# A change to a kernel

A Trainium2 kernel in raw Bass. Each change is traced through the code before it is run; then its result is given, and at the end why.

## The inputs

From the reference program:

~~~python
D_MODEL = 1024
BATCH = 1
SEQ = 512
DEPTH = 2
N_A_LAYERS = DEPTH // 2
N_B_LAYERS = DEPTH - N_A_LAYERS
CHUNK = 128
GMLP_WIDTH = 2 * D_MODEL
GMLP_GROUPS = 16
GMLP_GROUP_DIM = GMLP_WIDTH // GMLP_GROUPS
N_HEADS = 16
HEAD_DIM = D_MODEL // N_HEADS
Q_BLOCK = 128
FFN_HIDDEN = -(-8 * D_MODEL // (3 * 256)) * 256
EPS = 1e-6
DEPTH_2 = 1
D_PLE = 256
M_HEADS = 4
M_QK = 128
M_V = 256
M_WIDTH = M_HEADS * M_V
M_CHUNK = 64
CONV_W = 4
A_HEADS = 8
A_DH = 64
A_WIDTH = A_HEADS * A_DH
IDX_HEADS = 8
IDX_DH = 64
TOPK_MAX = 256
REL_BUCKETS = 32
REL_MAX_DIST = 128
D_MIX = M_WIDTH + A_WIDTH
PROJ_SIZES = [
    M_HEADS * M_QK,
    M_HEADS * M_QK,
    M_WIDTH,
    M_WIDTH,
    M_WIDTH,
    2 * M_HEADS,
    A_WIDTH,
    A_WIDTH,
    A_WIDTH,
    A_WIDTH,
    IDX_HEADS * IDX_DH,
    IDX_DH,
    IDX_HEADS,
]
PROJ_TOTAL = int(sum(PROJ_SIZES))
SPLIT_POINTS = [int(v) for v in np.cumsum(PROJ_SIZES)[:-1]]
_drawn_inputs = setup_inputs
def setup_inputs(seed=0):
    out = dict(first_inputs(seed))
    for name, value in second_inputs(seed + 1).items():
        if name != "x":
            out[name + "_2"] = value
    return out
def setup_inputs(seed=0):
    import zlib
    import numpy as np
    out = dict(_drawn_inputs(seed))
    spreads = {}
    factors = {'pre_mix_g': 2.991,
     'post_ffn_g': 2.735,
     'a_b_in': 8.0,
     'a_ln_g': 8.0,
     'a_ln_b': 48.082,
     'kv_ada_b': 7.92,
     'kv_norm_g': 3.852,
     'k_norm_g': 8.0,
     'b_q_norm_g': 6.575,
     'rel_bias_2': 3.218,
     'm_norm_2': 3.551}
    for name, (base, spread) in spreads.items():
        noise = np.random.default_rng([zlib.crc32(name.encode()), seed]).standard_normal(out[name].shape)
        drawn = base * np.exp(spread * noise) if base else spread * noise
        out[name] = __import__('jax').numpy.asarray(drawn.astype(out[name].dtype))
    for name, factor in factors.items():
        out[name] = (out[name] * factor).astype(out[name].dtype)
    return out
~~~

## The kernel

This version passes the check below. Parts that the changes do not touch are left out, as marked.

~~~python
from contextlib import ExitStack
import numpy as np
import concourse.bass as bass
from concourse import mybir
from concourse.alu_op_type import AluOpType as ALU
F32 = mybir.dt.float32
F32R = mybir.dt.float32r
ACT = mybir.ActivationFunctionType
ds = bass.ds
P = 128
T = 512
NB = T // P
D = 1024
DC = D // P
# ... lines 15 to 18 left out
NH, DH = 16, 64
MH, MQK, MV = 4, 128, 256
AH = 8
IH = 8
# ... lines 23 to 26 left out
TAKEN = -3e38
COLS = 256
KU = 4
RING = 4
REL_BUCKETS, REL_MAX_DIST = 32, 128
ADA_PE = 2
ADA_SETUP = 8
ADA_PAIRS = ADA_SETUP - 2
ADA_WIDE = 1024
# ... lines 36 to 42 stand in the diff
REL_COPIES = 32
O_MQ, O_MV, O_MO, O_MZ = 0, 1024, 2048, 3072
O_IF, O_AQ, O_AV, O_AZ, O_IXQ, O_IXK, O_IXW = 4096, 4104, 5128, 5640, 6152, 6664, 6728
def distance_buckets():
    dist = np.maximum(T - 1 - np.arange(UROW), 0)
    exact = REL_BUCKETS // 2
    ratio = np.maximum(dist, 1).astype(np.float32) / np.float32(exact)
    scale = np.float32(np.log(REL_MAX_DIST / exact))
    large = exact + (np.log(ratio) / scale * np.float32(REL_BUCKETS - exact)).astype(np.int32)
    bucket = np.where(dist < exact, dist, np.minimum(large, REL_BUCKETS - 1))
    return (bucket[None, :] == np.arange(REL_BUCKETS)[:, None]).astype(np.float32)
class Stage:
    def __init__(self, name, iters, kchunks, reader, token_major=False, second=None, wide=False):
# ... lines 56 to 62 left out
        self.groups = 2 * iters
# ... lines 64 to 78 left out
        s.unit0, s.group0, s.read0 = unit, group, count[s.reader]
# ... lines 80 to 84 left out
def build_program(nc, io):
    S = number_stages()
    ctx = ExitStack()
    with ctx:
        def sem(name):
            return ctx.enter_context(nc.semaphore(name))
        base = 16512
        cursor = [base]
        def place(name, shape, dt=F32, at=None):
            size = int(np.prod(shape[1:])) * 4
            if at is None:
                at = cursor[0]
                cursor[0] += (size + 31) // 32 * 32
            return nc.alloc_sbuf_tensor_at(name, shape, dt, offset=at)
        K = 1024
# ... lines 100 to 131 left out
        sq_at = cursor[0]
        sq = place("sq", [P, 2, T])
        ada_wide = place("ada_wide", [P, ADA_WIDE], at=cursor[0])
        inv_diag = place("inv_diag", [P, NB, P])
        gate_row = place("gate_row", [P, T])
        tmp = place("tmp", [P, 4, T])
        ada_acc = place("ada_acc", [P, 2, COLS])
        iw = place("iw", [P, NB, IH])
# ... lines 140 to 145 left out
        negmax = place("negmax", [P, 2, NB])
# ... lines 147 to 149 left out
        ph = cursor[0]
# ... lines 151 to 166 left out
        rows = place("rows", [P, 3, P], at=ph + 80 * K)
        c_row = place("c_row", [DC, P], at=ph + 81 * K + K // 2)
        act_hi = place("act_hi", [P, FC, T], F32R, at=ph)
        act_lo = place("act_lo", [P, FC, T], F32R, at=ph + 44 * K)
        xs_down = place("xs_down", [P, NB, D], at=ph + 16 * K)
        k_fox = place("k_fox", [P, DC, T], at=ph)
        q_fox = place("q_fox", [P, DC, T], at=ph + 16 * K)
        v_fox = place("v_fox", [P, NB, D], at=ph + 32 * K)
        gate = place("gate", [P, DC, T], at=ph + 48 * K)
# ... lines 176 to 182 stand in the diff
        gl_f = place("gl_f", [16, 5, T], at=ph + 83 * K)
        wf_raw = place("wf_raw", [P, DC, P], at=ph + 68 * K)
        wf_lo = place("wf_lo", [P, DC, P], F32R, at=ph + 68 * K)
        wf_hi = place("wf_hi", [P, DC, P], F32R, at=ph + 72 * K)
        og_hi = place("og_hi", [P, DC, T], F32R, at=ph)
        og_lo = place("og_lo", [P, DC, T], F32R, at=ph + 16 * K)
# ... lines 189 to 194 left out
        ixq = place("ixq", [P, 4, T], at=ph + 34 * K)
        ixk = place("ixk", [P, T], at=ph + 42 * K)
        aq = place("aq", [P, 4, T], at=ph + 50 * K)
        ak = place("ak", [P, 4, T], at=ph + 58 * K)
        av = place("av", [P, NB, AH * 64], at=ph + 66 * K)
# ... lines 200 to 205 left out
        xw_lo = place("xw_lo", [P, DC, XW], F32R, at=ph)
        xw_hi = place("xw_hi", [P, DC, XW], F32R, at=ph + 87 * K)
        xpad = place("xpad", [P, 2, 516], at=ph + 87 * K + 4608)
        m_e = place("m_e", [P, 1280], at=ph + 92 * K)
        m_s = place("m_s", [P, 2, 1280], at=h_at + 5 * K + K // 2)
        hm = place("hm", [P, NB, MH * MV], at=h_at + 16 * K)
# ... lines 212 to 218 stand in the diff
        mix_lo = place("mix_lo", [P, 12, T], F32R, at=ph + 50 * K)
        pt_hi = place("pt_hi", [P, 2, T], F32R, at=ph + 24 * K)
        pt_lo = place("pt_lo", [P, 2, T], F32R, at=ph + 28 * K)
        row_u = place("row_u", [AH, UROW], at=ph + 92 * K)
        one_hot = place("one_hot", [REL_BUCKETS, UROW], at=ph + 44 * K)
        acc = ctx.enter_context(nc.psum_tensor("acc", [P, 2, 2, T], F32))
        ms = ctx.enter_context(nc.psum_tensor("ms", [P, T], F32))
        ada_ps = ctx.enter_context(nc.psum_tensor("ada_ps", [P, T], F32))
        aux = ctx.enter_context(nc.psum_tensor("aux", [P, 2, T], F32))
# ... lines 228 to 231 left out
        acc_read = {"act": sem("acc_read_act"), "dve": sem("acc_read_dve")}
# ... lines 233 to 253 left out
        kq_ready, sw_zero, sw_split_hi, sw_split, f_ps, f_read = (sem(n) for n in (
            "kq_ready", "sw_zero", "sw_split_hi", "sw_split", "f_ps", "f_read"))
        ls_abs, ls_log, fox_d_ready, og_ps = (sem(n) for n in (
            "ls_abs", "ls_log", "fox_d_ready", "og_ps"))
        xw_ps, xw_read, iw_ps, ix_ps, ix_relu, ix_added = (sem(n) for n in (
            "xw_ps", "xw_read", "iw_ps", "ix_ps", "ix_relu", "ix_added"))
# ... lines 260 to 263 left out
            "row_u_ready", "dmask_ready", "mz_ready", "ogate_ready", "fg_ready", "em_ready"))
        mt_ps, mt_ready, mk_scaled, gb_ps, gb_ready, qk_ps = (sem(n) for n in (
            "mt_ps", "mt_ready", "mk_scaled", "gb_ps", "gb_ready", "qk_ps"))
        m_e_ready, m_s_ready, num_ps, r_ready, hm_sq, hm_ready = (sem(n) for n in (
            "m_e_ready", "m_s_ready", "num_ps", "r_ready", "hm_sq", "hm_ready"))
        mix_t, p_t, bdiag_ready, gain_ps, out_ready, hm_std, hm_scaled, diag_ready, ada_first_ps, v_norm_act, ln_ready, gain_ready = (sem(n) for n in (
# ... lines 270 to 279 stand in the diff
                for i in range(first, n):
                    body(i)
            else:
                with eng.Fori(first, n) as i:
                    body(i)
        def unit_no(st, i, j, x):
# ... lines 286 to 300 left out
        def columns(w, c0, step):
# ... lines 302 to 357 left out
        def load_stage(sp, name, ada=None, unroll=False, skip=0):
# ... lines 359 to 368 left out
            first = (skip + 1) // 2
            if unroll or st.iters - first <= 1 or st.per_body % RING:
                for i in range(first, st.iters):
                    body(i)
            else:
                with sp.Fori(first, st.iters) as i:
# ... lines 375 to 377 left out
        def done(st, i, j):
            return unit_no(st, i, j, len(st.units[j]) - 1) + 1 + RING
        def bank(b):
            return acc[:, b // 2, b % 2, :]
        OUT_BANKS = [[bank(0), bank(1), bank(2), bank(3)], [aux[:, 0, :], aux[:, 1, :], ms[:], ada_ps[:]]]
# ... lines 383 to 388 stand in the diff
            return bank(at)[:, T - width:T] if s == NB - 1 else bank(at)[:, 0:width]
        XG_BANKS = [ms[:], ada_ps[:]]
        WIDTH = [P * (b + 1) for b in range(NB)]
# ... lines 392 to 404 stand in the diff
                for e in range(2):
                    sp.wait_ge(a["mb_ready"], 2 * i + e + 1)
                    for rows, ap in source(2 * i + e):
                        sp.dma_start(a["rb"][rows, e, :], ap).then_inc(a["rb_in"][e], 16)
            times(sp, a["pairs"], body, unroll=a["toeplitz"])
        def attention_pool(pool, a):
            pool.nop().then_inc(a["mb_ready"], 2)
            def body(i):
# ... lines 413 to 419 stand in the diff
                        lo = (NB - 1 - b) * P if a["toeplitz"] else 0
# ... lines 421 to 493 stand in the diff
                            last = pe.transpose(out[:, c:c + P], a["p"][:, e, OFF[b] + s * P:OFF[b] + (s + 1) * P], ident[:])
                            c += P
                    last.then_inc(a["t_ps"], 1)
            def values(h):
                pe.wait_ge(a["pt_act"], h + 2)
                pe.wait_ge(a["pt_dve"], 2 * h + 4)
                pe.wait_ge(a["o_read"], h + 2)
# ... lines 501 to 536 stand in the diff
                for n, s in ((0, 0), (2, 2)):
                    dve.wait_ge(a["t_ps"], 3 * h + 7 + n)
                    dve.tensor_copy(a["pT"][:, PT_OFF[s]:PT_OFF[s] + TW[s]], T_BANKS[n][0][:, 0:TW[s]]).then_inc(a["pt_dve"], 1)
                dve.reciprocal(rowinv[:, e, :], rowsum[:, e, :]).then_inc(a["sum_read"], 1)
                dve.drain()
            def outputs(h, e):
                dve.wait_ge(a["o_ps"], h + 2)
# ... lines 544 to 557 stand in the diff
                outputs(n - 1, 1)
            attention_loop(dve, a, first, step, last)
        def lead(eng, name, split, epilogue, following, unroll=False, started=False):
            st = S[name]
            def body(i):
                if not (started and isinstance(i, int) and i == 0):
# ... lines 564 to 567 left out
            first = 1 if started and st.iters > 1 else 0
            if first:
                body(0)
            times(eng, st.iters - 1, body, unroll or st.per_body % RING != 0, first)
# ... lines 572 to 574 left out
            if following:
                split(eng, S[following], 0, 0, slice(0, 2) if S[following].wide else slice(None))
# ... lines 577 to 585 left out
        def split_hi(act, st, i, j, units=slice(None)):
            for x, (_, nk) in list(enumerate(st.units[j]))[units]:
                s = slot_of(st, i, j, x)
                act.wait_ge(landed[s], landed_value(st, i, j, x))
                part = slice(0, KU if st.wide else nk)
                act.activation(w_hi[:, s, part, :], raw[:, s, part, :], ACT.Copy).then_inc(w_split_hi, 1)
        def split_lo(eng, st, i, j, units=slice(None)):
            for x, (_, nk) in list(enumerate(st.units[j]))[units]:
                s = slot_of(st, i, j, x)
                eng.wait_ge(w_split_hi, unit_no(st, i, j, x) + 1)
                part = slice(0, KU if st.wide else nk)
# ... lines 597 to 611 left out
        def _(sp):
# ... lines 613 to 657 left out
            sp.dma_start(wf_raw[:, :, 0:NH], io["kv_w"][:, 2 * D:2 * D + NH].rearrange("(k p) n -> p k n", p=P)).then_inc(wf_in, 16)
# ... lines 659 to 683 left out
            sp.wait_ge(rel_u_out, 16 * AH)
# ... lines 685 to 690 left out
            sp.wait_ge(dx["lg_ready"], 4 * AH + 8)
# ... lines 692 to 700 left out
        def _(act):
# ... lines 702 to 746 left out
            def feature_block(name, b, col, shift, keep):
# ... lines 748 to 754 left out
                for k in range(4):
                    f = 4 + k
                    act.activation(feature_home(b, c, 1)[:, k * P:(k + 1) * P], src[:, k * P:(k + 1) * P], ACT.Identity if shift is not None else ACT.Copy,
                                   bias=shift[:, f:f + 1] if shift is not None else 0.0, scale=col[:, f:f + 1])
# ... lines 759 to 792 left out
            def squares_of_group(src, g):
                for b in range(NB):
                    act.activation(junk[:, b * COLS:(b + 1) * COLS], src[:, b, :], ACT.Square, accum_out=square_sum[:, g, b:b + 1])
                    if b % 2:
                        act.drain()
                        act.nop().then_inc(sq_ready, 1)
            def deviation(n):
                act.wait_ge(sum_ready, n + 1)
                act.activation(small[:, 0:NB], square_sum[:, 4, :], ACT.Sqrt, bias=eps[:], scale=1.0 / D).then_inc(std_ready, 1)
            def hi_chunks(name, n, hi, k0=0, free=None):
                for k in range(k0, k0 + n):
# ... lines 804 to 807 left out
                    act.activation(hi[:, k, :], tmp[:, c % 4, :], ACT.Copy).then_inc(h_hi, 1)
# ... lines 809 to 811 left out
            act.activation(small[:, 0:NB], square_sum[:, 4, :], ACT.Sqrt, bias=eps[:], scale=1.0 / D).then_inc(std_ready, 1)
            for k in range(DC):
                act.wait_ge(xt_ps, k + 1)
                act.activation(x_first[:, k, :], XT_BANKS[k % len(XT_BANKS)], ACT.Copy).then_inc(kept_ready, 1)
            split_hi(act, S["mlp_v"], 0, 0)
            hi_chunks("h0", DC, hh)
            def epi_v(st, i, j):
                act.wait_ge(v_added, 2 * i + j + 1)
                part = v[:, :, ds(COLS * (2 * i + j), COLS)]
                act.activation(part, part, ACT.Gelu_apprx_tanh).then_inc(v_gelu, 1)
# ... lines 822 to 825 left out
            act.activation(small[:, 0:NB], moments[:, :, 1], ACT.Sqrt, bias=eps[:]).then_inc(ln_std, 1)
            act.wait_ge(ln_ready, 1)
            for g in range(0, GC, V_PART):
                for b in range(NB // 2, NB):
                    part = v[:, b, g * P:(g + V_PART) * P]
                    act.activation(part, part, ACT.Identity, bias=ln_shift[:, b:b + 1], scale=small[:, 4 + b:5 + b]).then_inc(v_norm_act, 1)
            def epi_u(st, i, j):
# ... lines 833 to 837 left out
                ins.then_inc(acc_read["act"], 1)
# ... lines 839 to 845 left out
            def gu_epilogue(st, i, j):
                wait_sums(act, st, i, j)
                act.wait_ge(acc_read["dve"], st.read0 + 2 * i + j + 1)
                act.activation(tmp[:, j, :], sums(j)[:, 0, :], ACT.Silu).then_inc(sg_ready, 1)
            lead(act, "gu0", split_hi, gu_epilogue, "down0", started=True)
            output_stage(1, "down0", "k", "hkv", 2, xs_down, scol, mod[:, 48:56], True)
            def head_norm_epilogue(dst, c0):
                def epi(st, i, j):
# ... lines 854 to 860 left out
                    act.activation(dst[:, t:t + 2, :], sums(j), ACT.Copy).then_inc(acc_read["act"], 1)
# ... lines 862 to 864 left out
            def head_deviation(c):
                for m in range(2):
# ... lines 867 to 869 left out
                    act.activation(tmp[:, m, :], aux[:, m, :], ACT.Sqrt, bias=eps[:], scale=1.0 / DH).then_inc(hstd, 1)
            lead(act, "k", split_hi, head_norm_epilogue(k_fox, 0), "v", unroll=True, started=True)
            act.wait_ge(wf_in, 16)
            act.activation(wf_hi[:], wf_raw[:], ACT.Copy).then_inc(sw_split_hi, 1)
            def tokens_epilogue(dst):
                def epi(st, i, j):
                    wait_sums(act, st, i, j)
                    c = COLS * (2 * i + j)
                    act.activation(dst[:, :, c:c + COLS], sums_tok(j), ACT.Copy).then_inc(acc_read["act"], 1)
                return epi
            def log_sigmoid(ab, n):
# ... lines 881 to 883 left out
                act.activation(ab, ab, ACT.Ln, bias=1.0).then_inc(ls_log, 1)
# ... lines 885 to 893 left out
            def func_epilogue(dst, func):
                def epi(st, i, j):
                    wait_sums(act, st, i, j)
                    t = 4 * i + 2 * j
                    act.activation(dst[:, t:t + 2, :], sums(j), func).then_inc(acc_read["act"], 1)
# ... lines 899 to 903 left out
            lead(act, "gate", split_hi, gate_epilogue, "fox_out", unroll=True)
            split_hi(act, S["fox_out"], 0, 0, slice(2, 4))
            act.wait_ge(kq_ready, 16)
            attention_act(act, fx)
# ... lines 908 to 910 left out
            output_stage(3, "down1", "ixq", "h4", 2, xs_down, par_b[:, 72:80])
            def scaled_epilogue(dst, scale):
                def epi(st, i, j):
                    wait_sums(act, st, i, j)
                    t = 4 * i + 2 * j
                    act.activation(dst[:, t:t + 2, :], sums(j), ACT.Copy, scale=scale).then_inc(acc_read["act"], 1)
                return epi
            def ixq_epilogue(st, i, j):
                scaled_epilogue(ixq, 64.0 ** -0.5)(st, i, j)
                if j == 0:
                    act.wait_ge(xw_in, 16 * 5)
                    act.activation(xw_hi[:], xw_raw[:], ACT.Copy).then_inc(sw_split_hi, 1)
            lead(act, "ixq", split_hi, ixq_epilogue, "mqk", unroll=True, started=True)
            def conv_epilogue(st, i, j):
# ... lines 925 to 933 stand in the diff
                    act.wait_ge(conv_ready, t)
                else:
                    act.wait_ge(xpad_zero, 1)
                act.activation(xpad[:, :, 3:3 + T], sums(j), ACT.Copy).then_inc(acc_read["act"], 1)
                act.drain().then_inc(xpad_ready, 1)
                for m in range(2):
                    dst = mq[:, t + m, :] if t + m < MH else mk[:, t + m - MH, :]
                    act.wait_ge(conv_ready, t + m + 1)
                    act.activation(dst, tmp[:, 2 + m, :], ACT.Silu).then_inc(conv_used, 1)
            lead(act, "mqk", split_hi, conv_epilogue, "mv", unroll=True)
            def mv_epilogue(st, i, j):
                wait_sums(act, st, i, j)
                act.activation(mv[:, :, 2 * i + j, 0:MV], sums_tok(j), ACT.Copy).then_inc(acc_read["act"], 1)
            lead(act, "mv", split_hi, mv_epilogue, "aqk", unroll=True)
            act.activation(mk[:], mk[:], ACT.Copy, scale=MQK ** -0.5).then_inc(mk_scaled, 1)
            def aqk_epilogue(st, i, j):
                wait_sums(act, st, i, j)
                t = 4 * i + 2 * j
                dst = aq[:, t:t + 2, :] if t < 4 else ak[:, t - 4:t - 2, :]
                act.activation(dst, sums(j), ACT.Copy, scale=64.0 ** -0.5 if t < 4 else 1.0).then_inc(acc_read["act"], 1)
            lead(act, "aqk", split_hi, aqk_epilogue, "av", unroll=True)
# ... lines 955 to 960 left out
            act.activation(gate_row[0:MH, :], gate_row[0:MH, :], ACT.Exp, scale=-1.0).then_inc(em_ready, 1)
            def mz_epilogue(st, i, j):
# ... lines 963 to 966 left out
                act.activation(tmp[:, 2:4, :], sums(j), ACT.Silu).then_inc(acc_read["act"], 1)
                act.drain().then_inc(mz_ready, 1)
            lead(act, "mz", split_hi, mz_epilogue, "az", unroll=True)
            act.nop().then_inc(m_e_ready, 1)
            act.nop().then_inc(hm_sq, 1)
            def decays(h):
                act.wait_ge(gb_ready, h + 2)
                act.wait_ge(m_s_ready, h + 1)
                for s in range(NB):
                    bias = mt[:, 0, s, ds(h, 1)]
# ... lines 977 to 980 left out
            act.wait_ge(rel_u_out, 16 * AH)
            decays(0)
            lead(act, "az", split_hi, func_epilogue(az, ACT.Silu), "mix_out", unroll=True)
            def head_squares(h):
# ... lines 985 to 990 left out
                act.nop().then_inc(hm_sq, 1)
# ... lines 992 to 997 left out
            act.activation(m_stat[:, 3], m_stat[:, 2], ACT.Sqrt, bias=eps[:], scale=1.0 / MV).then_inc(hm_std, 1)
# ... lines 999 to 1008 left out
            def ple_epilogue(st, i, j):
                if j == 0:
# ... lines 1011 to 1013 left out
                    act.wait_ge(acc_read["dve"], st.read0 + 2 * i + 2)
                    act.activation(tmp[:, 0:2, :], sums(0), ACT.Sigmoid).then_inc(sg_ready, 1)
# ... lines 1016 to 1023 left out
        def _(pool):
# ... lines 1025 to 1044 left out
            def lo_chunks(name, n, hi, lo, k0=0):
                for k in range(k0, k0 + n):
                    c = CH[name] + k
                    pool.wait_ge(h_hi, c + 1)
                    pool.tensor_tensor(lo[:, k, :], tmp[:, c % 4, :], hi[:, k, :].bitcast(F32), ALU.subtract).then_inc(h_ready, 1)
# ... lines 1050 to 1054 left out
            def lo_block(name, b):
                for half in range(2):
                    c = CH[name] + 2 * b + half
                    part = slice(4 * half, 4 * half + 4)
                    pool.wait_ge(h_hi, c + 1)
                    pool.tensor_tensor(hl[:, part, tokens_of(b)], block_chunk(c), hh[:, part, tokens_of(b)].bitcast(F32), ALU.subtract).then_inc(h_ready, 1)
# ... lines 1061 to 1142 left out
        def _(pe):
# ... lines 1144 to 1327 left out
            pe.transpose(aux[:, 0, 0:DC], c_row[:], ident[0:DC, 0:DC]).then_inc(c_ps, 1)
# ... lines 1329 to 1336 left out
            for n, r in enumerate((112, 104, 74)):
                pe.transpose(bank(1 + n)[:, 0:r], rows[0:r, n, :], ident[0:r, 0:r]).then_inc(par_t, 1)
# ... lines 1339 to 1408 left out
            def head_squares(c):
                for t in (c, c + 1):
# ... lines 1411 to 1413 left out
                    pe.matmul(aux[:, t % 2, :], head_ones[:], sq[:, t % 2, :], start=True, stop=True).then_inc(hs_ps, 1)
# ... lines 1415 to 1423 left out
            def forget_gates(i, j):
                if (i, j) == (0, 0):
                    head_squares(6)
                if (i, j) == (1, 0):
# ... lines 1428 to 1432 left out
                    ins.then_inc(f_ps, 1)
# ... lines 1434 to 1442 left out
            def to_features(src, k, done_sem, chunk, first):
# ... lines 1444 to 1448 left out
            pe.wait_ge(fx["o_read"], NH + 2)
            for k in range(DC):
                to_features(fx["o"], k, og_ps, CH["og"] + k, CH["og"])
# ... lines 1452 to 1457 left out
            gemm("ixq", hh, hl, h_ready, CH["h4"], unroll=True, n=3)
            pe.wait_ge(sw_split, 2)
            for n in range(2):
                for k in range(DC):
                    wh, wl = xw_hi[:, k, n * P:(n + 1) * P], xw_lo[:, k, n * P:(n + 1) * P]
                    ins = products(aux[:, n, :], ((wh, hh[:, k, :]), (wh, hl[:, k, :]), (wl, hh[:, k, :])), k == 0, k == DC - 1)
            ins.then_inc(xw_ps, 1)
            def indexer_beside(i, j, k):
                if (i, j, k) == (0, 0, 1):
                    pe.wait_ge(xw_read, 1)
                    rows_iw = slice(X_IW - P, X_IW - P + IH)
# ... lines 1469 to 1484 stand in the diff
            pe.wait_ge(gates_in, 64)
            pe.wait_ge(ix_relu, 3 * IH)
            pe.matmul(aux[0:AH, 0, :], rel[:], one_hot[:, 0:T], start=True, stop=True)
            pe.matmul(aux[0:AH, 1, 0:UROW - T], rel[:], one_hot[:, T:UROW], start=True, stop=True).then_inc(u_ps, 1)
            gemm("mv", hh, hl, h_ready, CH["h4"], unroll=True)
            gemm("aqk", hh, hl, h_ready, CH["h4"], unroll=True)
            gemm("av", hh, hl, h_ready, CH["h4"], unroll=True)
            gemm("mo", hh, hl, h_ready, CH["h4"], unroll=True)
            gemm("mz", hh, hl, h_ready, CH["h4"], unroll=True)
            pe.nop().then_inc(qk_ps, 1)
            pe.nop().then_inc(num_ps, 1)
            pe.wait_ge(em_ready, 1)
            pe.wait_ge(row_u_ready, 1)
            for n, src in enumerate((sq[0:MH, 0, :], gate_row[0:MH, :])):
                for b in range(NB):
                    c = (n * NB + b) * MH
                    ins = pe.matmul(ada_ps[:, c:c + MH], src[:, b * P:(b + 1) * P], ident[0:MH, 0:MH], start=True, stop=True)
            ins.then_inc(mt_ps, 1)
            pe.wait_ge(mt_ready, 1)
            def head_gates(h):
                pe.wait_ge(gb_ready, h + 1)
                pe.matmul(ms[:], sel[:, h, :], inv_diag[0:MH].rearrange("p b t -> p (b t)"), start=True, stop=True).then_inc(gb_ps, 1)
            head_gates(0)
            gemm("az", hh, hl, h_ready, CH["h4"], unroll=True)
            pe.wait_ge(acc_read["act"], S["az"].read0 + S["az"].groups + 2)
            def head_products(h):
                pe.wait_ge(m_s_ready, h + 1)
# ... lines 1512 to 1515 left out
            def head_values(h, e):
                pe.wait_ge(m_s_ready, h + 2)
# ... lines 1518 to 1536 left out
            pe.wait_ge(dx["o_read"], AH + 2)
# ... lines 1538 to 1548 left out
            def x_chunks(i, j):
                g = 2 * i + j
                for k in range(max(2 * g - 2, 0), 2 * g + (2 if g == S["mix_out"].groups - 1 else 0)):
                    pe.wait_ge(acc_read["dve"], S["mix_out"].read0 + k // 2 + 3)
# ... lines 1553 to 1566 left out
        def _(dve):
            dve.nop().then_inc(acc_read["dve"], 2)
            dve.nop().then_inc(ada_used, 2)
# ... lines 1570 to 1585 left out
            def wide_finish(q):
                dve.wait_ge(ada_sum, ADA_SETUP - ADA_PAIRS + q + 1)
                cols = slice(2 * ADA_SETUP + DC * q, 2 * ADA_SETUP + DC * (q + 1))
                dve.tensor_tensor(mod[:, cols], ada_ps[:, 0:DC], par_a[:, cols], ALU.add).then_inc(ada_col, 1)
# ... lines 1590 to 1612 left out
            def normed(name, col, shift=None, keep=False, kept=None, kept_sem=None):
                for k in range(DC):
# ... lines 1615 to 1625 left out
                    dve.tensor_scalar(tmp[:, c % 4, :], src, col[:, k:k + 1], shift[:, k:k + 1] if shift is not None else None,
                                      ALU.mult, ALU.add if shift is not None else ALU.bypass).then_inc(t_ready, 1)
# ... lines 1628 to 1650 left out
            def output_tail(n, name, dst, col, shift=None, keep=False):
                def update(b):
                    r = small[:, 4 + b:5 + b]
                    dve.wait_ge(sq_ready, 8 * n + 4 + b + 1)
                    dve.tensor_tensor(OUT_BANKS[1][b], OUT_BANKS[1][b], gain_row[:, T:D], ALU.mult)
                    dve.wait_ge(std_ready, 1 + NB * n + b + 1)
                    dve.reciprocal(r, small[:, b:b + 1])
                    dve.drain()
                    for g in range(2):
                        part = x_tok[:, b, g * T:(g + 1) * T]
                        ins = dve.scalar_tensor_tensor(part, OUT_BANKS[g][b], r, part, ALU.mult, ALU.add)
                    ins.then_inc(x_ready, 1)
                    if b % 2:
                        dve.drain().then_inc(acc_read["dve"], 1)
                def scale(b):
# ... lines 1666 to 1687 left out
                def low_part(b):
                    for half in range(2):
                        c = CH[name] + 2 * b + half
                        part = slice(4 * half, 4 * half + 4)
# ... lines 1692 to 1746 left out
            def v_epilogue(st, i, j):
# ... lines 1748 to 1754 left out
                dve.tensor_tensor(v[:, :, c:c + COLS], sums_tok(j), b_in[:, c:c + COLS].unsqueeze(1).broadcast_to([P, NB, COLS]),
                                  ALU.add).then_inc(acc_read["dve"], 1)
# ... lines 1757 to 1780 left out
            for g in range(0, GC, V_PART):
                for b in range(NB // 2):
                    part = v[:, b, g * P:(g + V_PART) * P]
                    dve.tensor_scalar(part, part, moments[:, b, 0:1], small[:, 4 + b:5 + b], ALU.subtract, ALU.mult).then_inc(v_norm, 1)
            def mixed_pair(p):
                for g in (2 * p, 2 * p + 1):
# ... lines 1787 to 1789 left out
                    dve.scalar_tensor_tensor(tmp[:, c % 4, :].rearrange("p (b t) -> p b t", b=NB), aux[:, g % 2, :].rearrange("p (b t) -> p b t", b=NB),
                                             par_c[:, 34 + g:35 + g], q_bias[:, g:g + 1, :].broadcast_to([P, NB, P]),
                                             ALU.mult, ALU.add).then_inc(mix_read, 1)
                dve.wait_ge(acc_read["act"], S["mlp_u"].read0 + p + 3)
                dve.drain()
                for g in (2 * p, 2 * p + 1):
                    c = CH["y"] + g
                    dve.tensor_tensor(tmp[:, c % 4, :], tmp[:, c % 4, :], u[:, g, :], ALU.mult).then_inc(t_ready, 1)
# ... lines 1798 to 1809 left out
            def gated(st, l, i, j):
# ... lines 1811 to 1814 left out
                dve.tensor_tensor(tmp[:, 2 + j, :], sums(j)[:, 1, :], tmp[:, j, :], ALU.mult).then_inc(acc_read["dve"], 1)
                dve.drain()
                dve.tensor_copy(act_hi[:, ds(f, 1), :], tmp[:, 2 + j:3 + j, :]).then_inc(a_hi, 1)
# ... lines 1818 to 1831 left out
            def head_norm(dst, gain, c0):
                for k in range(DC):
# ... lines 1834 to 1837 left out
                    dve.scalar_tensor_tensor(dst[:, k, :], dst[:, k, :], gain, tmp[:, c % 2, :], ALU.mult, ALU.mult).then_inc(kq_ready, 1)
# ... lines 1839 to 1850 left out
            dve.wait_ge(f_ps, 1)
            dve.wait_ge(gates_in, 64)
            dve.tensor_scalar(gl_f[:, 0, :], aux[0:NH, 0, :], kvbf[:], None, ALU.add).then_inc(f_read, 1)
# ... lines 1854 to 1860 left out
            for k in range(DC):
# ... lines 1862 to 1864 left out
                dve.tensor_tensor(tmp[:, c % 4, :], aux[:, k % 2, :], gate[:, k, :], ALU.mult).then_inc(t_ready, 1)
# ... lines 1866 to 1868 left out
            def gu1_body(i):
                for j in range(2):
                    gated(S["gu1"], 1, i, j)
            times(dve, S["gu1"].iters, gu1_body)
# ... lines 1873 to 1877 left out
            dve.tensor_copy(ixk[:], aux[:, 0, :])
            rows_iw = slice(X_IW - P, X_IW - P + IH)
            dve.tensor_scalar(sq[rows_iw, 0, :], aux[rows_iw, 1, :], IH ** -0.5, None, ALU.mult)
            for m, c in enumerate((X_IF, X_FG)):
                dve.tensor_copy(sq[0:MH, m, :], aux[c - P:c - P + MH, 1, :])
            dve.memset(mv[:, :, :, MV:MV + 1], 1.0)
            dve.memset(xpad[:, :, 0:3], 0.0).then_inc(xpad_zero, 1)
            dve.drain().then_inc(xw_read, 1)
            dve.wait_ge(iw_ps, 1)
            dve.tensor_copy(iw[:].rearrange("p b h -> p (b h)"), ms[:, 0:NB * IH])
            dve.drain()
            def add_head(n):
                b, h = 1 + n // IH, n % IH
# ... lines 1891 to 1900 stand in the diff
                if t >= 2:
                    dve.wait_ge(conv_used, t - 1)
                out = tmp[:, 2 + m, :]
                dve.tensor_scalar(out, xpad[:, m, 0:T], par_c[:, t:t + 1], None, ALU.mult)
                for w in range(1, 4):
                    dve.drain()
                    ins = dve.scalar_tensor_tensor(out, xpad[:, m, w:w + T], par_c[:, 8 * w + t:8 * w + t + 1], out, ALU.mult, ALU.add)
                ins.then_inc(conv_ready, 1)
            for g in range(S["mqk"].groups):
                for n in range(IX_STEP * g, IX_STEP * (g + 1)):
# ... lines 1911 to 1914 left out
            for b in range(1, NB):
                diag = score[:, OFF[b] - P + b * P:OFF[b] - P + (b + 1) * P]
                dve.tensor_tensor(diag, diag, tri[:], ALU.add)
            dve.drain()
            for b in range(1, NB):
                part = score[:, OFF[b] - P:OFF[b] - P + WIDTH[b]]
                work = tmp[:, 0, 0:WIDTH[b]]
# ... lines 1922 to 1949 left out
            dve.tensor_tensor(gate_row[0:MH, :], run_max, sq[0:MH, 1, :], ALU.add).then_inc(fg_ready, 1)
            dve.nop().then_inc(gb_ready, 1)
            dve.wait_ge(mt_ps, 1)
            dve.tensor_copy(mt[:].rearrange("p n b h -> p (n b h)"), ada_ps[:, 0:2 * NB * MH]).then_inc(mt_ready, 1)
            dve.drain()
            def head_decays(h):
# ... lines 1956 to 1959 left out
                dve.tensor_tensor(tmp[:, 1, :].rearrange("p (b t) -> p b t", b=NB), tmp[:, 0, :].rearrange("p (b t) -> p b t", b=NB),
                                  tri_t[:].unsqueeze(1).broadcast_to([P, NB, P]), ALU.add).then_inc(gb_ready, 1)
            def head_weights(h, e):
# ... lines 1963 to 1966 left out
                ins.then_inc(m_s_ready, 1)
            def head_outputs(h):
# ... lines 1969 to 1976 left out
                dve.reciprocal(m_stat[:, 1, ds(h, 1), :].rearrange("p a b -> p (a b)"), den).then_inc(r_ready, 1)
# ... lines 1978 to 1981 left out
            dve.nop().then_inc(hm_ready, 1)
            dve.nop().then_inc(m_s_ready, 1)
# ... lines 1984 to 1993 left out
            def head_scales():
# ... lines 1995 to 1999 left out
                for b in range(NB):
                    part = hm[:, b, :].rearrange("p (h d) -> p h d", h=MH)
# ... lines 2002 to 2005 left out
            for k in range(12):
# ... lines 2007 to 2012 left out
                else:
                    dve.tensor_tensor(tmp[:, c % 4, :], aux[:, k % 2, :], az[:, k - 8, :], ALU.mult).then_inc(t_ready, 1)
            st = S["mix_out"]
            def x_chunk(k):
# ... lines 2017 to 2019 left out
                dve.tensor_copy(tmp[:, c % 4, :], XG_BANKS[k % 2]).then_inc(t_ready, 1)
            for g in range(st.groups):
                wait_sums(dve, st, g // 2, g % 2)
                part = x_tok[:, :, g * COLS:(g + 1) * COLS]
                dve.tensor_tensor(part, part, sums_tok(g % 2), ALU.add).then_inc(acc_read["dve"], 1)
# ... lines 2025 to 2028 left out
            for k in range(2):
# ... lines 2030 to 2032 left out
                dve.tensor_copy(tmp[:, c % 4, :], aux[:, k, :]).then_inc(t_ready, 1)
            st = S["ple"]
            for i in range(st.iters):
                dve.wait_ge(sg_ready, 2 * FC + i + 1)
                dve.nop().then_inc(acc_read["dve"], 1)
                dve.drain()
                wait_sums(dve, st, i, 1)
                dve.tensor_tensor(tmp[:, 2:4, :], sums(1), tmp[:, 0:2, :], ALU.mult).then_inc(acc_read["dve"], 1)
                dve.drain()
                part = x_tok[:, :, i * COLS:(i + 1) * COLS]
# ... lines 2043 to 2068 left out
~~~

## The check

Each version is built for the chip and then run in the instruction-level simulator with its race detector on. The run must end, and the outputs must be finite and agree with the reference within bounds. A version can fail by a data race, a semaphore race, a deadlock, NaN or inf, wrong values, a read of memory that it has not written, or a refusal by the build. The simulator fills memory that was never written with NaN and refuses most reads of bytes that still belong to an earlier tile.

## Change 1, to the kernel above

~~~diff
--- before.py
+++ after.py
@@ -36,7 +36,6 @@
 ADA_WIDES = 12
 ADA_SLOTS = 48
 IX_STEP = 6
-IX_CHUNKS = 2
 V_PART = 4
 TAIL = 4
 UROW = 640
@@ -176,7 +175,6 @@
         fx = {
             "rb": place("fox_rb", [P, 2, T], at=ph + 64 * K), "mb": place("fox_mb", [P, 2, 1280], at=ph + 68 * K),
             "mask": place("fox_mask", [P, 1280], at=ph + 78 * K),
-            "qz": place("fox_qz", [P, 2, T], at=ph + 94 * K),
             "o": place("fox_o", [P, NB, D], at=h_at),
             "p": place("fox_p", [P, 2, 1280], at=h_at + 16 * K), "pT": place("fox_pT", [P, 1280], at=h_at + 26 * K),
         }
@@ -212,7 +210,6 @@
         dx = {
             "rb": place("dsa_rb", [P, 2, T], at=gain_at), "mb": place("dsa_mb", [P, 2, 1280], at=ph + 87 * K),
             "p": place("dsa_p", [P, 2, 1280], at=ph + 16 * K), "pT": place("dsa_pT", [P, 1280], at=ph + 26 * K),
-            "qz": place("dsa_qz", [P, 2, T], at=sq_at),
             "o": place("dsa_o", [P, NB, AH * 64], at=h_at + 8 * K), "mask": dmask,
         }
         mix_hi = place("mix_hi", [P, 12, T], F32R, at=ph)
@@ -270,10 +267,11 @@
             "mix_t", "p_t", "bdiag_ready", "gain_ps", "out_ready", "hm_std", "hm_scaled", "diag_ready", "ada_first_ps", "v_norm_act", "ln_ready", "gain_ready"))
         for kind, a in (("fox", fx), ("dsa", dx)):
             a["rb_in"] = [sem(f"{kind}_rb_in{e}") for e in range(2)]
-            for n in ("mb_ready", "staged", "s_ps", "lg_ready", "e_ready", "t_ps", "pt_act", "pt_dve", "o_ps", "o_read", "sum_read", "zeroed"):
+            for n in ("mb_ready", "s_ps", "lg_ready", "e_ready", "t_ps", "pt_act", "pt_dve", "o_ps", "o_read", "sum_read"):
                 a[n] = sem(f"{kind}_{n}")
-        fx.update(q=q_fox, k=k_fox, v=v_fox, pairs=NH // 2, toeplitz=False, rb_dmas=1, qz_free=(f_ps, 1), mb_free=None)
-        dx.update(q=aq, k=ak, v=av, pairs=AH // 2, toeplitz=True, rb_dmas=P // REL_COPIES, qz_free=(mt_ps, 1), mb_free=(m_s_ready, MH + 1))
+        fx.update(q=q_fox, k=k_fox, v=v_fox, pairs=NH // 2, toeplitz=False, rb_dmas=1, mb_free=None,
+                  banks_free=((acc_read["act"], 2 + S["gate"].read0 + S["gate"].groups),))
+        dx.update(q=aq, k=ak, v=av, pairs=AH // 2, toeplitz=True, rb_dmas=P // REL_COPIES, banks_free=(), mb_free=(m_s_ready, MH + 1))
         block = ctx.enter_context(nc.Block())
         def times(eng, n, body, unroll=False, first=0):
             if n - first <= 1 or unroll:
@@ -383,6 +381,8 @@
         GAIN_BANKS = [(aux[:, 0, :], aux[:, 1, :])] * 2 + [(ms[:], ada_ps[:]), (aux[:, 0, :], aux[:, 1, :])]
         XB_BANKS = [(bank(0), aux[:, 0, :]), (bank(1), aux[:, 1, :]), (aux[:, 0, :], aux[:, 1, :]), (ms[:], ada_ps[:])]
         XT_BANKS = [ms[:], aux[:, 0, :], aux[:, 1, :], bank(2), bank(3)]
+        IX_BANKS = [aux[:, 0, :], aux[:, 1, :], ms[:], ada_ps[:]]
+        IX_HOMES = [tmp[:, 0, :], tmp[:, 1, :], inv_diag[:].rearrange("p b t -> p (b t)"), gate_row[:]]
         M_BANKS = [aux[:, 0, :], aux[:, 1, :], ada_ps[:], bank(3)]
         def qk_part(s):
             at, width = (0, 1, 2, 1)[s], P * (NB - s)
@@ -392,13 +392,20 @@
         OFF = [sum(WIDTH[:b]) for b in range(NB)]
         TW = [P * (NB - s) for s in range(NB)]
         TOFF = [sum(TW[:s]) for s in range(NB)]
-        T_BANKS = [(aux[:, 0, :], (0,)), (aux[:, 1, :], (1, 3)), (ada_ps, (2,))]
+        T_BANKS = [(aux[:, 0, :], (0,)), (aux[:, 1, :], (1, 3)), (ms[:, T // 2:T], (2,))]
+        S_BANKS = [[bank(0)[:, 0:P], bank(2)[:, 0:T // 2], bank(0)[:, P:T], bank(1)],
+                   [bank(3)[:, 0:P], bank(2)[:, T // 2:T], bank(3)[:, P:T], ada_ps[:]]]
+        S_PARTS = [[(0, 0), (0, 1), (1, 0), (2, 1)], [(2, 0), (1, 1), (3, 0), (3, 1)]]
+        L_PARTS = [[(0, 0), (1, 0)], [(2, 0), (3, 0)], [(0, 1), (2, 1)], [(1, 1)], [(3, 1)]]
+        L_ORDER = [p for part in L_PARTS for p in part]
+        L_DONE = [4, 8]
+        S_FREE = {(0, 0): 3, (0, 1): 6, (1, 0): 7, (2, 1): 6, (2, 0): 9, (1, 1): 10, (3, 0): 4, (3, 1): 8}
+        S_READ = {(0, 0): 1, (1, 0): 3, (2, 0): 5, (3, 0): 7, (0, 1): 4, (2, 1): 4, (1, 1): 6, (3, 1): 8}
         PT_OFF = {0: 0, 1: T, 3: T + TW[1], 2: 2 * T}
         def attention_loop(eng, a, first, step, last):
             first()
             with eng.Fori(1, a["pairs"]) as i:
-                step(i, 0)
-                step(i, 1)
+                step(i)
             last(2 * a["pairs"])
         def attention_sp(sp, a, source):
             def body(i):
@@ -413,7 +420,7 @@
                 for e in range(2):
                     h = 2 * i + e
                     pool.wait_ge(a["rb_in"][e], 16 * a["rb_dmas"] * (i + 1))
-                    pool.wait_ge(a["lg_ready"], 4 * h + 4)
+                    pool.wait_ge(a["lg_ready"], 8 * i + L_DONE[e])
                     if isinstance(h, int) and h == 1 and a["mb_free"]:
                         pool.wait_ge(*a["mb_free"])
                     for b in range(NB):
@@ -421,73 +428,60 @@
                         last = pool.tensor_tensor(a["mb"][:, e, OFF[b]:OFF[b] + WIDTH[b]], a["rb"][:, e, lo:lo + WIDTH[b]],
                                                   a["mask"][:, OFF[b]:OFF[b] + WIDTH[b]], ALU.add)
                     last.then_inc(a["mb_ready"], 1)
-            pool.wait_ge(*a["qz_free"])
-            pool.drain()
-            pool.memset(a["qz"][64:P, 0, :], 0.0)
-            pool.memset(a["qz"][0:64, 1, :], 0.0).then_inc(a["zeroed"], 1)
-            pool.drain()
             body(0)
             with pool.Fori(1, a["pairs"]) as i:
                 body(i)
         def attention_act(act, a):
             act.nop().then_inc(a["pt_act"], 1)
-            def stage(i):
-                act.wait_ge(a["s_ps"], 8 * i + 1)
-                for e in range(2):
-                    half = slice(64 * e, 64 * e + 64)
-                    act.activation(a["qz"][half, e, :].unsqueeze(1), a["q"][half, ds(i, 1), :], ACT.Copy).then_inc(a["staged"], 1)
-            def exps(h, e):
-                act.wait_ge(a["sum_read"], h + 1)
-                for b in range(NB):
-                    act.wait_ge(a["lg_ready"], 4 * h + b + 9)
-                    part = a["p"][:, e, OFF[b]:OFF[b] + WIDTH[b]]
-                    act.activation(part, part, ACT.Exp, bias=negmax[:, e, b:b + 1], scale=-1.0,
+            def exps(i, part):
+                for b, e in L_PARTS[part]:
+                    n = L_ORDER.index((b, e))
+                    if b == 0:
+                        act.wait_ge(a["sum_read"], 2 * i + e + 1)
+                    act.wait_ge(a["lg_ready"], 8 * i + n + 9)
+                    cols = a["p"][:, e, OFF[b]:OFF[b] + WIDTH[b]]
+                    act.activation(cols, cols, ACT.Exp, bias=negmax[:, e, b:b + 1], scale=-1.0,
                                    accum_out=rowsum[:, e, b:b + 1]).then_inc(a["e_ready"], 1)
             def copy(h):
                 act.wait_ge(a["o_ps"], h + 1)
                 act.wait_ge(a["t_ps"], 3 * h + 8)
                 act.activation(a["pT"][:, T:2 * T], T_BANKS[1][0], ACT.Copy).then_inc(a["pt_act"], 1)
             def first():
-                stage(0)
-                exps(0, 0)
-                stage(1)
-                exps(1, 1)
+                for part in range(3):
+                    exps(0, part)
                 copy(0)
-            def step(i, e):
-                h = 2 * i + e
-                if e:
-                    stage(i + 1)
-                exps(h, e)
-                copy(h - 1)
-            first()
-            with act.Fori(1, a["pairs"] - 1) as i:
-                step(i, 0)
-                step(i, 1)
-            n = 2 * a["pairs"]
-            exps(n - 2, 0)
-            copy(n - 3)
-            exps(n - 1, 1)
-            copy(n - 2)
-            copy(n - 1)
+                exps(0, 3)
+                exps(0, 4)
+            def step(i):
+                exps(i, 0)
+                copy(2 * i - 1)
+                exps(i, 1)
+                exps(i, 2)
+                copy(2 * i)
+                exps(i, 3)
+                exps(i, 4)
+            def last(n):
+                copy(n - 1)
+            attention_loop(act, a, first, step, last)
         def attention_pe(pe, a):
             pe.nop().then_inc(a["t_ps"], 6)
-            pe.nop().then_inc(a["s_ps"], 1)
             pe.nop().then_inc(a["o_ps"], 1)
-            def scores(i, e):
-                h = 2 * i + e
-                pe.wait_ge(a["staged"], 2 * i + e + 1)
-                for b in range(NB):
-                    pe.wait_ge(a["lg_ready"], 4 * h + b + 5)
-                    pe.matmul(bank(b)[:, 0:WIDTH[b]], a["qz"][:, e, b * P:(b + 1) * P],
-                              a["k"][:, ds(i, 1), 0:WIDTH[b]].rearrange("p a t -> p (a t)"),
+            def scores(i, part):
+                for b, e in S_PARTS[part]:
+                    rows = slice(64 * e, 64 * e + 64)
+                    pe.wait_ge(a["lg_ready"], 8 * i + S_FREE[b, e])
+                    pe.matmul(S_BANKS[e][b], a["q"][rows, i, b * P:(b + 1) * P], a["k"][rows, i, 0:WIDTH[b]],
                               start=True, stop=True).then_inc(a["s_ps"], 1)
-            def transposes(h, e):
-                pe.wait_ge(a["e_ready"], 4 * h + 4)
+            def transposes(h):
+                e = h % 2
+                pe.wait_ge(a["e_ready"], 8 * (h // 2) + L_DONE[e])
                 for n, (out, blocks) in enumerate(T_BANKS):
                     if n == 1:
                         pe.wait_ge(a["pt_act"], h + 1)
                     else:
                         pe.wait_ge(a["pt_dve"], 2 * h + 1 + n // 2)
+                    if n == 2:
+                        pe.wait_ge(a["o_read"], h + 2)
                     c = 0
                     for s in blocks:
                         for b in range(s, NB):
@@ -501,36 +495,40 @@
                 for b in range(NB):
                     for s in range(b + 1):
                         c = PT_OFF[s] + (b - s) * P
-                        last = pe.matmul(ms[:, b * 64:b * 64 + 64], a["pT"][:, c:c + P], a["v"][:, s, ds(h * 64, 64)],
+                        last = pe.matmul(ms[:, b * 64:b * 64 + 64], a["pT"][:, c:c + P], a["v"][:, s, h * 64:h * 64 + 64],
                                          start=s == 0, stop=s == b)
                 last.then_inc(a["o_ps"], 1)
-            def first():
-                pe.wait_ge(a["zeroed"], 1)
-                scores(0, 0)
-                scores(0, 1)
-                transposes(0, 0)
-            def step(i, e):
-                scores(i, e)
-                values(2 * i + e - 2)
-                transposes(2 * i + e - 1, 1 - e)
-            def last(n):
-                values(n - 2)
-                transposes(n - 1, 1)
-                values(n - 1)
-            attention_loop(pe, a, first, step, last)
+            for s, value in a["banks_free"]:
+                pe.wait_ge(s, value)
+            scores(0, 0)
+            scores(0, 1)
+            transposes(0)
+            for i in range(1, a["pairs"]):
+                scores(i, 0)
+                values(2 * i - 2)
+                transposes(2 * i - 1)
+                scores(i, 1)
+                values(2 * i - 1)
+                transposes(2 * i)
+            n = 2 * a["pairs"]
+            values(n - 2)
+            transposes(n - 1)
+            values(n - 1)
         def attention_dve(dve, a):
             dve.nop().then_inc(a["lg_ready"], 8)
             dve.nop().then_inc(a["pt_dve"], 2)
             dve.nop().then_inc(a["o_read"], 2)
             dve.nop().then_inc(a["sum_read"], 2)
-            def soft(h, e):
-                dve.wait_ge(a["mb_ready"], h + 3)
-                dve.wait_ge(a["t_ps"], 3 * h + 3)
-                for b in range(NB):
-                    dve.wait_ge(a["s_ps"], 4 * h + b + 2)
+            def soft(i, part):
+                for b, e in L_PARTS[part]:
+                    h = 2 * i + e
+                    if b == 0:
+                        dve.wait_ge(a["mb_ready"], h + 3)
+                        dve.wait_ge(a["t_ps"], 3 * h + 3)
+                    dve.wait_ge(a["s_ps"], 8 * i + S_READ[b, e])
                     dve.memset(spacer[:, 4 * e + b:4 * e + b + 1], 0.0)
-                    part = slice(OFF[b], OFF[b] + WIDTH[b])
-                    dve.tensor_tensor_reduce(a["p"][:, e, part], bank(b)[:, 0:WIDTH[b]], a["mb"][:, e, part], -1.0, 3e38,
+                    cols = slice(OFF[b], OFF[b] + WIDTH[b])
+                    dve.tensor_tensor_reduce(a["p"][:, e, cols], S_BANKS[e][b], a["mb"][:, e, cols], -1.0, 3e38,
                                              ALU.add, ALU.min, negmax[:, e, b:b + 1]).then_inc(a["lg_ready"], 1)
             def copies(h, e):
                 dve.wait_ge(a["o_ps"], h + 1)
@@ -544,14 +542,20 @@
                 dve.tensor_tensor(a["o"][:, :, ds(h * 64, 64)], ms[:, 0:NB * 64].rearrange("p (b d) -> p b d", b=NB),
                                   rowinv[:, e, :].unsqueeze(2).broadcast_to([P, NB, 64]), ALU.mult).then_inc(a["o_read"], 1)
             def first():
-                soft(0, 0)
-                soft(1, 1)
+                for part in range(4):
+                    soft(0, part)
                 copies(0, 0)
-            def step(i, e):
-                h = 2 * i + e
-                soft(h, e)
-                outputs(h - 2, e)
-                copies(h - 1, 1 - e)
+                soft(0, 4)
+            def step(i):
+                soft(i, 0)
+                outputs(2 * i - 2, 0)
+                copies(2 * i - 1, 1)
+                soft(i, 1)
+                soft(i, 2)
+                outputs(2 * i - 1, 1)
+                soft(i, 3)
+                copies(2 * i, 0)
+                soft(i, 4)
             def last(n):
                 outputs(n - 2, 0)
                 copies(n - 1, 1)
@@ -925,9 +929,9 @@
                 for n in range(IX_STEP * (2 * i + j), IX_STEP * (2 * i + j + 1)):
                     w = WIDTH[1 + n // IH]
                     act.wait_ge(ix_ps, n + 1)
-                    if n >= 2:
-                        act.wait_ge(ix_added, n - 1)
-                    act.activation(tmp[:, n % 2, 0:w], aux[:, n % 2, 0:w], ACT.Relu).then_inc(ix_relu, 1)
+                    if n >= 4:
+                        act.wait_ge(ix_added, n - 3)
+                    act.activation(IX_HOMES[n % 4][:, 0:w], IX_BANKS[n % 4][:, 0:w], ACT.Relu).then_inc(ix_relu, 1)
                 wait_sums(act, st, i, j)
                 t = 4 * i + 2 * j
                 if t >= 2:
@@ -1469,16 +1473,17 @@
                     for b in range(NB):
                         ins = pe.transpose(ms[:, b * IH:(b + 1) * IH], sq[rows_iw, 0, b * P:(b + 1) * P], ident[rows_iw, rows_iw])
                     ins.then_inc(iw_ps, 1)
-                if (i, j, k) == (0, 0, DC - IX_CHUNKS):
+                if (i, j, k) == (0, 0, 3):
                     pe.wait_ge(acc_read["act"], S["mqk"].read0 + 2)
-                per_chunk = IX_STEP // IX_CHUNKS
-                n0 = IX_STEP * (2 * i + j) + per_chunk * (k - (DC - IX_CHUNKS))
-                for n in range(n0, n0 + per_chunk if k >= DC - IX_CHUNKS else n0):
+                if k % 2 == 0 or k == 1:
+                    return
+                n0 = IX_STEP * (2 * i + j) + k - 3
+                for n in (n0, n0 + 1):
                     b, h = 1 + n // IH, n % IH
                     half = slice(64 * (h % 2), 64 * (h % 2) + 64)
-                    if n >= 2:
-                        pe.wait_ge(ix_relu, n - 1)
-                    pe.matmul(aux[:, n % 2, 0:WIDTH[b]], ixq[half, h // 2, b * P:(b + 1) * P], ixk[half, 0:WIDTH[b]],
+                    if n >= 4:
+                        pe.wait_ge(ix_relu, n - 3)
+                    pe.matmul(IX_BANKS[n % 4][:, 0:WIDTH[b]], ixq[half, h // 2, b * P:(b + 1) * P], ixk[half, 0:WIDTH[b]],
                               start=True, stop=True).then_inc(ix_ps, 1)
             gemm("mqk", hh, hl, h_ready, CH["h4"], unroll=True, before_chunk=indexer_beside)
             pe.wait_ge(one_hot_in, 16)
@@ -1891,10 +1896,10 @@
                 part = score[:, OFF[b] - P:OFF[b] - P + WIDTH[b]]
                 dve.wait_ge(ix_relu, n + 1)
                 if h == 0:
-                    dve.tensor_scalar(part, tmp[:, n % 2, 0:WIDTH[b]], iw[:, b, h:h + 1], None, ALU.mult).then_inc(ix_added, 1)
+                    dve.tensor_scalar(part, IX_HOMES[n % 4][:, 0:WIDTH[b]], iw[:, b, h:h + 1], None, ALU.mult).then_inc(ix_added, 1)
                 else:
                     dve.drain()
-                    dve.scalar_tensor_tensor(part, tmp[:, n % 2, 0:WIDTH[b]], iw[:, b, h:h + 1], part, ALU.mult, ALU.add).then_inc(ix_added, 1)
+                    dve.scalar_tensor_tensor(part, IX_HOMES[n % 4][:, 0:WIDTH[b]], iw[:, b, h:h + 1], part, ALU.mult, ALU.add).then_inc(ix_added, 1)
             def convolve(t):
                 m = t % 2
                 dve.wait_ge(xpad_ready, t // 2 + 1)
~~~

### Trace

1. Hunks in diff order.
- IX_CHUNKS is removed. Buffers `fox_qz` and `dsa_qz` are removed.
- Semaphores `staged` and `zeroed` and the field `qz_free` are removed. `banks_free` is added.
- IX_BANKS is aux0, aux1, ms, ada_ps. IX_HOMES is tmp0, tmp1, inv_diag, gate_row.
- T_BANKS[2] moves from ada_ps to ms[256:512]. S_BANKS, S_PARTS, L_PARTS, S_FREE and S_READ are new.
- Pool: the `lg_ready` threshold becomes 8i+4 or 8i+8. The qz wait, drains and memsets go.
- ACT: staging goes, and exps come in parts. PE: scores read q and k on 64 rows, and the loop is unrolled. DVE: soft comes in parts.
- Indexer: relu, matmul and add rotate over four banks and homes. Issue moves to chunks 3, 5 and 7.

2. Score banks. `s_ps` now starts at 0 and rises in the order (0,0)=1, (0,1)=2, (1,0)=3, (2,1)=4, (2,0)=5, (1,1)=6, (3,0)=7, (3,1)=8. S_READ has those values, with (0,1) at 4 because (2,1) shares bank 3. `lg_ready` starts at 8 and L_ORDER is (0,0),(1,0),(2,0),(3,0),(0,1),(2,1),(1,1),(3,1).
- Bank 0: (2,0) waits 8i+9, so (0,0) is read. The next (0,0) waits 8(i+1)+3 = 8i+11, so (2,0) is read.
- Bank 2: (1,1) waits 8i+10, after the read of (1,0). The next (1,0) waits 8i+15, after (1,1).
- Bank 3: the next (0,1) waits 8i+14, after (2,1). Bank 1 waits 8i+12 and ada_ps waits 8i+16, each after its own last read.
Row tiles 0 and 64 share only bank 2, with a DVE read between them. Every bank is covered.

3. Can ms carry outputs and transposes together? `transposes(h)` at n=2 waits `o_read` h+2; `o_read` starts at 2, so outputs(h-1) has finished. `values(h)` waits `pt_dve` 2h+4, so copies(h) has read ms[256:512]. Each values group ends before the next start flag, so cleared bits do no harm. The two uses alternate under semaphores.

4. Is there a cycle in the attention loop? First trip: scores(0,1) needs `lg_ready` 9 and 10, which soft(0,0) gives from `s_ps` 1 and 3. transposes(0) needs `e_ready` 4, given by exps(0,1); ACT copy(0) needs `t_ps` 8; DVE copies(0,0) needs `t_ps` 9. Trip i=1: scores(1,0) needs `lg_ready` up to 15, reached by soft(0,3), before copies(0,0). values(0) needs `pt_act` 2 and `pt_dve` 4. transposes(1) needs `e_ready` 8 and `o_read` 3, and outputs(0) follows soft(1,0), whose scores are issued already. copies(1) then needs `o_ps` 2 and `t_ps` 12. scores(1,1) follows, then values(1) with `pt_act` 3 from copy(1). transposes(2) needs `e_ready` 12 and `o_read` 4. Last: values(n-2), transposes(n-1), values(n-1) meet outputs and copies in the same order. No cycle appears.

5. Removed waits. Fox mb at 68K to 78K lies over wf_raw and wf_hi. Pool body(0) still waits `lg_ready` 4, issued by DVE after its `dve.wait_ge(f_ps, 1)`. For the dsa pair the same DVE increment follows its waits on xw_ps results and the convolutions; head 1 keeps `mb_free`. Whether Pool writes the fox mask shortly before body(0) without a drain is in lines left out.

6. Who orders q and k for PE now that `staged` is gone? Fox q and k come from DVE `head_norm`. PE waits `lg_ready` 3, raised by a DVE nop after the forget-gate work, whose full text is left out. For dsa, aq and ak come from ACT, and PE waits `acc_read["act"]` through az before head_products. Nothing printed breaks this.

7. Indexer homes. n=0..3 need no slot wait; n≥4 waits `ix_added` n-3, the add of n-4. n=4 waits 1, n=23 waits 20, which is right. PE at n≥4 waits `ix_relu` n-3, the relu that read the same bank. Issue counts: chunks 3, 5 and 7 give n0 = 0, 2, 4 for group 0, so six per group, and 24 in four groups. The parity of the half repeats with n mod 4, so each bank keeps one row tile. The steady rotation is sound.

8. First use of each new bank. What precedes n=2 on ms? At (0,0,1) PE waits `xw_read` 1 and runs `pe.transpose(ms[:, b * IH:(b + 1) * IH], ...)`, raising `iw_ps`. DVE does `dve.wait_ge(iw_ps, 1)`, then `dve.tensor_copy(iw[:]..., ms[:, 0:NB * IH])`, then a drain with no increment.
PE goes on. At chunk 3 it waits `acc_read["act"]` at mqk.read0+2, an ACT count about the ixq sums, and issues n=0 and 1 to aux. At chunk 5, n0=2: `if n >= 4` skips the wait, and the matmul writes `IX_BANKS[2][:, 0:256]`, which is ms[:, 0:256]. That covers the 32 columns DVE is to read.

9. Could anything else hold PE until that copy ends? `xw_read` is raised before the copy. The first DVE increment after it is `ix_added` 1, from add_head(0). ACT needs `ix_added` only from n=4, and PE needs `ix_relu` only from n=4. ACT's conv_epilogue waits on `conv_ready` only from t≥2. The gemm's weight waits are partly left out, but the printed splitting is by the ACT and Pool style helpers, and no printed DVE line splits weights. So PE write n=2 and the DVE read of ms are unordered. Before the change the indexer wrote only aux, released by `xw_read`. The Trainium skill's PSUM page says that the chip does not arbitrate between TensorE writing and VectorE reading one bank and quadrant; it raises a collision. Here the same bytes are involved too.

10. Other first uses: ada_ps at n=3 has earlier readers on DVE, all before the drain that raises `xw_read`. inv_diag and gate_row are first written by ACT after `ix_ps` 3 and 4, behind PE's earlier matmuls and that same drain. Their later writers are partly left out.

11. Weighing. Attention counts and bank tables hold. The fault is ms at n=2: no semaphore chain leads from the iw copy to PE's matmul, whatever the timing, so a race detector should report it. If DVE lagged, iw would be wrong as well, but the unordered access comes first. The forecast is a data race on ms.

Verdict before the run: it fails with a data race (chance of passing: 10 in 100).

### Result

The version failed with a data race.

~~~text
PsumBankConflict: PSUM bank conflict (core 0): PE WRITE(ms) and the earlier DVE READ(ms) both use PSUM bank 4, partitions 0-31, and nothing orders them: the earlier instruction is DVE instruction #905 and engine PE is only synchronized with DVE instructions through #904.
Prior Instruction I-16477 : DVE TensorCopy wait:S[iw_ps]>=1 out=[dt.float32@iw_83_set:[[32, 128], [1, 32]]] in=[dt.float32@ms_set:[[512, 128], [1, 32]]] 
Current Instruction I-11539 :  PE Matmult out=[dt.float32@ms_set:[[512, 128], [1, 256]]] in=[dt.float32@ixk_136_set:[[512, 64], [1, 256]], dt.float32@ixq_135_set+640:[[2048, 64], [1, 128]]] start_tensor_calc=True stop_tensor_calc=True tile_size=(64, 128) tile_position=(0, 0)  update:S[ix_ps]++1
~~~

## Trying a fix

Steps 8 and 9 found it: the PE write is n=2 into `IX_BANKS[2]`, PSUM bank 4, and DVE #905 is the `iw` copy from `ms`. PE's `xw_read` 1 reaches only #904. A repair must count the drain after that copy, before n=2.

~~~diff
--- before.py
+++ after.py
@@ -1484,4 +1484,6 @@
                     if n >= 4:
                         pe.wait_ge(ix_relu, n - 3)
+                    elif n == 2:
+                        pe.wait_ge(xw_read, 2)
                     pe.matmul(IX_BANKS[n % 4][:, 0:WIDTH[b]], ixq[half, h // 2, b * P:(b + 1) * P], ixk[half, 0:WIDTH[b]],
                               start=True, stop=True).then_inc(ix_ps, 1)
@@ -1891,5 +1893,5 @@
             dve.wait_ge(iw_ps, 1)
             dve.tensor_copy(iw[:].rearrange("p b h -> p (b h)"), ms[:, 0:NB * IH])
-            dve.drain()
+            dve.drain().then_inc(xw_read, 1)
             def add_head(n):
                 b, h = 1 + n // IH, n % IH
~~~

The drain after the copy now raises `xw_read` to 2, and PE waits for it before n=2. DVE needs only `iw_ps`, raised at chunk 1, so no cycle forms. The second increment follows the first on one engine, so waits for 1 stay safe. The main risk is a fault hidden behind this one: later users of `inv_diag` and `gate_row`, or the second attention's first bank writes without `staged`, which rest partly on left-out lines. Chance of passing: 77 in 100.

The patched version passed the check.

The pass confirms that DVE's drain behind the `iw` copy, counted by PE as `xw_read` 2, closes the race; the patched version was not run on a chip. It cures the fault with one wait and one increment. The try says that a repair must count the drain, which is too strict: an increment on the `iw` `dve.tensor_copy` itself fires when the copy completes and would order the pair too (not run). What the patch gives up is PE issuing n=2 while DVE still copies `iw`. The same wait could stand at chunk 3, beside `pe.wait_ge(acc_read["act"], S["mqk"].read0 + 2)`, where it would hold n=0 and 1 too.

## Why change 1 failed

The deciding rule is in the message and in the Trainium skill's PSUM page: TensorE writing and VectorE reading one bank and quadrant must be ordered. The page reports a collision error and mostly wrong read data on overlap, so a chip is exposed too, whenever the two overlap (not run). It would also be exposed if the write came first, since the copy would then read indexer products in place of `iw`. Before the change the indexer wrote only `aux`, whose DVE readers `xw_read` 1 covers; that protected these lines.

The trace in hindsight. The cause was reached; steps 8 and 9 decided it, with the exact pair and columns. Step 9 has one false remark: "ACT's conv_epilogue waits on `conv_ready` only from t≥2". The same epilogue also has `act.wait_ge(conv_ready, t + m + 1)`, which waits for 1 and then 2 at t = 0. It comes after the group's `wait_sums`, past n = 2 on PE, so the finding stands. Step 9 on weight splitting, step 10 on the later writers of `inv_diag` and `gate_row`, and steps 5 and 6 on the fox mask and forget-gate work rested partly on left-out lines. The patched version passed with the attention tables unchanged, which bears out steps 2 to 4 in the simulator and settles there the doubts of steps 5 and 6. No second fault showed.

To carry over. When a rotation gains banks and its reuse wait starts only after the first round, check each added bank's first write against the last earlier access to that bank, read or write, by every other engine. A release raised before that access does not cover it.
